# A change to a kernel

A Trainium2 kernel in Tile for eight cores. Each change is traced through the code before it is run; then its result is given, and at the end why.

## The inputs

From the reference program:

~~~python
D_MODEL = 1024
BATCH = 1
SEQ = 1024
DEPTH = 1
EXPAND = 2
D_MIX = EXPAND * D_MODEL
HEAD_DIM = 64
D_SSD = D_MIX // 2
D_SB = D_MIX - D_SSD
N_SSD_HEADS = D_SSD // HEAD_DIM
N_SB_HEADS = D_SB // HEAD_DIM
SSD_GROUPS = 2
SSD_STATE = 128
CONV_WIDTH = 4
D_CONV = D_SSD + 2 * SSD_GROUPS * SSD_STATE
SSD_CHUNK = 128
SB_BLOCK = 128
D_FF = -(-8 * D_MODEL // (3 * 256)) * 256
N_MOD = 6
EPS = 1e-6
IN_SPLITS = [int(s) for s in np.cumsum([D_SSD, D_CONV, N_SSD_HEADS, D_SB, D_SB])]
D_IN_PROJ = IN_SPLITS[-1] + D_SB
kernel_name = "hymba_ssd_stickbreaking_adaln_block"
_drawn_inputs = setup_float32
def setup_float32(seed: int = 0) -> dict:
    key = jax.random.key(0)
    ks = jax.random.split(key, 24)
    f32 = jnp.float32
    nrm = lambda k, shape, s: jax.random.normal(k, shape, f32) * s
    dt0 = jnp.exp(jax.random.uniform(ks[8], (DEPTH, N_SSD_HEADS), f32,
                                     float(np.log(1e-3)), float(np.log(1e-1))))
    dt_bias = dt0 + jnp.log(-jnp.expm1(-dt0))
    return {
        "x": nrm(ks[0], (BATCH, SEQ, D_MODEL), 1.0),
        "c": nrm(ks[1], (BATCH, D_MODEL), 1.0),
        "w_ada": nrm(ks[2], (DEPTH, D_MODEL, N_MOD * D_MODEL), 0.5 * D_MODEL ** -0.5),
        "b_ada": nrm(ks[3], (DEPTH, N_MOD * D_MODEL), 0.01),
        "norm1_w": 1.0 + nrm(ks[4], (DEPTH, D_MODEL), 0.02),
        "w_in": nrm(ks[5], (DEPTH, D_MODEL, D_IN_PROJ), D_MODEL ** -0.5),
        "conv_w": nrm(ks[6], (DEPTH, CONV_WIDTH, D_CONV), CONV_WIDTH ** -0.5),
        "conv_b": nrm(ks[7], (DEPTH, D_CONV), 0.01),
        "dt_bias": dt_bias,
        "a_log": jnp.log(jax.random.uniform(ks[9], (DEPTH, N_SSD_HEADS), f32, 1.0, 16.0)),
        "d_skip": 1.0 + nrm(ks[10], (DEPTH, N_SSD_HEADS), 0.02),
        "ssd_norm_w": 1.0 + nrm(ks[11], (DEPTH, D_SSD), 0.02),
        "q_norm_w": 1.0 + nrm(ks[12], (DEPTH, HEAD_DIM), 0.02),
        "k_norm_w": 1.0 + nrm(ks[13], (DEPTH, HEAD_DIM), 0.02),
        "w_out": nrm(ks[14], (DEPTH, D_MIX, D_MODEL), D_MIX ** -0.5),
        "norm2_w": 1.0 + nrm(ks[15], (DEPTH, D_MODEL), 0.02),
        "w_gate": nrm(ks[16], (DEPTH, D_MODEL, D_FF), D_MODEL ** -0.5),
        "w_up": nrm(ks[17], (DEPTH, D_MODEL, D_FF), D_MODEL ** -0.5),
        "w_down": nrm(ks[18], (DEPTH, D_FF, D_MODEL), D_FF ** -0.5),
    }
def setup_float32(seed=0):
    import zlib
    import numpy as np
    out = dict(_drawn_inputs(seed))
    spreads = {}
    factors = {'b_ada': 4.602,
     'norm1_w': 8.0,
     'conv_b': 47.218,
     'd_skip': 64.0,
     'ssd_norm_w': 24.376,
     'q_norm_w': 8.0,
     'k_norm_w': 8.0,
     'norm2_w': 8.0}
    for name, (base, spread) in spreads.items():
        noise = np.random.default_rng([zlib.crc32(name.encode()), seed]).standard_normal(out[name].shape)
        drawn = base * np.exp(spread * noise) if base else spread * noise
        out[name] = __import__('jax').numpy.asarray(drawn.astype(out[name].dtype))
    for name, factor in factors.items():
        out[name] = (out[name] * factor).astype(out[name].dtype)
    return out
def setup_inputs():
    return {k: jnp.asarray(v).astype(jnp.bfloat16) for k, v in setup_float32(0).items()}
~~~

## The kernel

This version passes the check below. Parts that the changes do not touch are left out, as marked.

~~~python
from concourse import mybir
import concourse.bass as bass
import contextlib
F = mybir.dt.float32
B = mybir.dt.bfloat16
A = mybir.ActivationFunctionType
O = mybir.AluOpType
AX = mybir.AxisListType
RG = [list(range(8))]
MESH = ("core_a", "core_b", "hbm")
EPS = 1e-6
def input_shard_spec():
    return {
        "c": (None, MESH),
        "w_ada": (None, MESH, None),
        "dt_bias": (None, MESH),
        "a_log": (None, MESH),
        "d_skip": (None, MESH),
    }
def rev(ap):
    (ps, pn), (s, n) = ap.ap
    return bass.AP(ap.tensor, ap.offset + s * (n - 1), [[ps, pn], [-s, n]])
def kernel(tc, ins, outs):
    nc = tc.nc
    out = outs[0]
    sy, ac, ve, gp, pe = nc.sync, nc.scalar, nc.vector, nc.gpsimd, nc.tensor
    x = ins["x"][0]
    w_in = ins["w_in"][0]
    w_ada = ins["w_ada"][0]
    hs = lambda half: slice(half * 512, (half + 1) * 512)
    NOSYNC = mybir.DependencyInfo(mybir.DependencyClass.NoSync, mybir.DependencyReason.DATA)
    SYNC = mybir.DependencyInfo(mybir.DependencyClass.Sync, mybir.DependencyReason.DATA)
    SETOF = {A.Sigmoid: "sig", A.Softplus: "sp", A.Exp: "exp", A.Silu: "silu"}
    def preload(func):
        act(tiny[:], cs[:], func)
    phase = {"set": None, "cur": [], "prev": []}
    def act(dst, src, func, **kw):
        i = ac.activation(dst, src, func, **kw)
        s = SETOF[func]
        if s != phase["set"]:
            phase["set"], phase["prev"], phase["cur"] = s, phase["cur"], []
        for nm in phase["prev"]:
            tc.add_manual_dep(i.ins, nm, NOSYNC, reason="table order")
        phase["cur"].append(i.ins.name)
        return i
    stream = []
    def chunk(dst, src, depth=3):
        i = sy.dma_start(out=dst, in_=src)
        if len(stream) >= depth:
            tc.add_manual_dep(i.ins, stream[-depth], SYNC, reason="paced weight stream")
        stream.append(i.ins.name)
    es = contextlib.ExitStack()
    cst = es.enter_context(tc.sbuf_pool(name="cst", bufs=1))
    xpp = es.enter_context(tc.sbuf_pool(name="xpp", bufs=1, side="right"))
    frcm = tc.sbuf_pool(name="front", bufs=1, side="right")
    frp = frcm.__enter__()
    early = tc.sbuf_pool(name="early", bufs=1, side="right")
    ea = early.__enter__()
    ident = cst.tile([128, 128], B, name="ident")
    gp.memset(ident[:], 0.0)
    gp.affine_select(out=ident[:], in_=ident[:], pattern=[[1, 128]], compare_op=O.not_equal, fill=1.0,
                     base=0, channel_multiplier=-1)
    mhalf = cst.tile([128, 16], F, name="mhalf")
    gp.memset(mhalf[:], -0.5)
    warm = cst.tile([128, 512], B, name="warm")
    ve.memset(warm[:], 0.0)
    alog = cst.tile([128, 2], B, name="alog")
    cw = cst.tile([128, 1], B, name="c_col")
    sy.dma_start(out=cw[:], in_=ins["c"][0].rearrange("(p o) -> p o", o=1))
    xp = [xpp.tile([128, 2, 1024], B, name=f"xp{i}", tag="xp", bufs=4) for i in range(4)]
    xt = [xp[i // 2][:, i % 2, :] for i in range(8)]
    def xload(i):
        return sy.dma_start(out=xp[i][:], in_=x[i * 256:(i + 1) * 256, :].rearrange("(n p) d -> p n d", p=128))
    sy.dma_start(out=alog[:], in_=ins["a_log"][0].partition_broadcast(128))
    xload(0)
    wa1 = ea.tile([128, 2048], B, name="wa1")
# ... lines 77 to 82 left out
    cols = {"k": 3600 + pid * 128, "q": 2576 + pid * 128, "v": 4624 + pid * 128,
            "x": 1024 + pid * 128, "B": 2048 + g * 128, "C": 2304 + g * 128, "z": pid * 128}
    def wcols(c0, n=128):
        return w_in[:, bass.ds(c0, n)].rearrange("(k p) d -> p k d", p=128)
    def wload(n):
        wt[n] = ea.tile([128, 8, 128], B, name="w_" + n)
        return sy.dma_start(out=wt[n][:], in_=wcols(cols[n]))
    rows = ea.tile([128, 128], B, name="rows")
    ve.memset(rows[:], 0.0)
    rows2 = ea.tile([128, 128], B, name="rows2")
# ... lines 93 to 96 left out
    dtb = cst.tile([128, 2], B, name="dtb")
    dsk = cst.tile([128, 1], B, name="dsk")
    ones = cst.tile([128, 128], B, name="ones")
    ve.memset(ones[:], 1.0)
    U = cst.tile([128, 128], B, name="U")
    gp.affine_select(out=U[:], in_=ones[:], pattern=[[1, 128]], compare_op=O.is_ge, fill=0.0,
                     base=0, channel_multiplier=-1)
    mneg = cst.tile([128, 128], B, name="mneg")
    gp.memset(mneg[:], 0.0)
    gp.affine_select(out=mneg[:], in_=mneg[:], pattern=[[1, 128]], compare_op=O.is_ge, fill=-1e30,
                     base=0, channel_multiplier=-1)
    hb = cst.tile([128, 2], B, name="hb")
# ... lines 109 to 111 left out
    ps = es.enter_context(tc.psum_pool(name="ps", bufs=1))
    cnt = [0]
    def pt(tag, shape=(128, 512), dt=F, bufs=1):
        cnt[0] += 1
        return ps.tile(list(shape), dt, tag=tag, name=f"{tag}_{cnt[0]}", bufs=bufs)
    mmt = lambda: pt("mm", bufs=2)
    lgt = lambda dt=F: pt("lg", (128, 1024), dt, bufs=2)
    tpt = lambda: pt("tp", (128, 1024), B)
    avt = lambda: pt("av")
# ... lines 121 to 123 left out
    cs = cst.tile([128, 1], F, name="cs")
    tiny = cst.tile([128, 1], F, name="tiny")
    act(cs[:], cw[:], A.Exp, scale=-1.0)
    ve.tensor_scalar(out=cs[:], in0=cs[:], scalar1=1.0, scalar2=None, op0=O.add)
    ve.reciprocal(cs[:], cs[:])
    aa = cst.tile([128, 2], F, name="aa")
    act(aa[:], alog[:], A.Exp)
    csf = cst.tile([128, 1], F, name="csf")
    ve.tensor_tensor(out=csf[:], in0=cs[:], in1=cw[:], op=O.mult)
    csil = cst.tile([128, 2], B, name="csil")
    ve.tensor_copy(csil[:, 0:1], csf[:])
    ve.tensor_tensor(out=csil[:, 1:2], in0=csf[:], in1=csil[:, 0:1], op=O.subtract)
    def mods(wa, n, nm):
        mp = avt()
        for j in range(n):
            pe.matmul(mp[:, 2 * j:2 * j + 2], lhsT=wa[j // 8][:, (j % 8) * 128:(j % 8 + 1) * 128], rhs=csil[:], start=True, stop=True)
        mine = cst.tile([128, n], F, name="mine" + nm)
        last = ve.tensor_reduce(out=mine[:], in_=mp[:, 0:2 * n].rearrange("p (j t) -> p j t", t=2), axis=AX.X, op=O.add)
        every = cst.tile([128, 8, n], F, name="every" + nm)
        with tc.collective(replica_groups=RG, shared_outs=[every[:]], sems=1) as cc:
            (recv,) = cc.sems
            inc = cc.remote_dma_broadcast_einops(every[:], mine[:], remote_sem=recv, repeat="R p f -> S p R f")
            cc.wait_inc(recv, inc, acquire=[every[:]])
        return last, every
    def modsum(every, n, nm):
        md = cst.tile([128, n], F, name="md" + nm)
        ve.tensor_reduce(out=md[:], in_=every[:].rearrange("p r j -> p j r"), axis=AX.X, op=O.add)
        return md
    ss = cst.tile([128, 8], F, name="ss")
    rs = cst.tile([128, 8], F, name="rs")
    rsh = cst.tile([128, 8], B, name="rsh")
    dg = ea.tile([128, 8, 128], B, name="dg")
    junk = ea.tile([128, 2, 1024], B, name="junk")
    def invsqrt(dst, src, n, scale, eps=EPS):
        ve.tensor_scalar(out=dst, in0=src, scalar1=scale, scalar2=eps, op0=O.mult, op1=O.add)
        gp.tensor_tensor(out=dst, in0=dst, in1=mhalf[:, 0:n], op=O.pow)
    def xnorm(i0, both=False):
        ac.activation(junk[:, 1, :], xt[i0], A.Square, accum_out=ss[:, i0:i0 + 1])
        if both:
            ac.activation(junk[:, 0, :], xt[i0 + 1], A.Square, accum_out=ss[:, i0 + 1:i0 + 2])
        else:
            ve.scalar_tensor_tensor(out=junk[:, 0, :], in0=xt[i0 + 1], scalar=1.0, in1=xt[i0 + 1], op0=O.mult,
                                    op1=O.mult, accum_out=ss[:, i0 + 1:i0 + 2])
        sl = slice(i0, i0 + 2)
        invsqrt(rs[:, sl], ss[:, sl], 2, 1.0 / 1024)
        if not both:
            diagrs(i0)
    def diagrs(i0):
        for i in (i0, i0 + 1):
            ve.tensor_scalar(out=dg[:, i, :], in0=ident[:], scalar1=rs[:, i:i + 1], scalar2=None, op0=O.mult)
    hT = ea.tile([128, 8, 1024], B, name="hT")
    def xtrans(half, dst):
        for j in range(4):
            i = half * 4 + j
            for k in dst:
                pe.matmul(dst[k][:, j * 128:(j + 1) * 128], lhsT=xt[i][:, k * 128:(k + 1) * 128], rhs=dg[:, i, :],
                          start=True, stop=True)
    def xtk(half, dst):
        for k in dst:
            for j in range(4):
                i = half * 4 + j
                pe.matmul(dst[k][:, j * 128:(j + 1) * 128], lhsT=xt[i][:, k * 128:(k + 1) * 128], rhs=dg[:, i, :],
                          start=True, stop=True)
    def evac(half, dst):
        for k in dst:
            if k in (2, 3, 5, 7):
                ve.tensor_scalar(out=hT[:, k, hs(half)], in0=dst[k], scalar1=a1[:, k:k + 1], scalar2=sh1[:, k:k + 1],
                                 op0=O.mult, op1=O.add)
            else:
                ac.activation(hT[:, k, hs(half)], dst[k], A.Identity, scale=a1[:, k:k + 1], bias=sh1[:, k:k + 1])
    def six():
        l0, l1 = lgt(), lgt()
        t0, v0 = pt("tp"), avt()
        return {0: l0[:, 0:512], 1: l0[:, 512:1024], 2: l1[:, 0:512], 3: l1[:, 512:1024], 4: t0[:], 5: v0[:]}
    xnorm(0)
    last, every1 = mods([wa1[:, 0:1024], wa1[:, 1024:2048]], 16, "1")
    i = xload(3)
    tc.add_manual_dep(i.ins, last.ins.name, SYNC, reason="exchange first")
    rp = tpt()
    pe.transpose(rp[:, 0:128], rows[:], ident[:])
    col1 = cst.tile([128, 56], F, name="col1")
    ve.tensor_copy(col1[:], rp[:, 0:56])
    wt["dt"] = ea.tile([128, 8, 2], B, name="w_dt")
    i = sy.dma_start(out=wt["dt"][:], in_=wcols(2560 + pid * 2, 2))
    tc.add_manual_dep(i.ins, last.ins.name, SYNC, reason="exchange first")
    for n in ("k", "q"):
        i = wload(n)
        tc.add_manual_dep(i.ins, last.ins.name, SYNC, reason="exchange first")
# ... lines 212 to 220 left out
    ET = mybir.EngineType
    fixed = tc.manual_schedule(engines={ET.PE, ET.Activation, ET.DVE})
    fixed.__enter__()
    md1 = modsum(every1, 16, "1")
    sh1 = cst.tile([128, 8], F, name="sh1")
    a1 = cst.tile([128, 8], F, name="a1")
    ve.tensor_tensor(out=sh1[:], in0=md1[:, 0:8], in1=col1[:, 0:8], op=O.add)
    ve.tensor_tensor(out=a1[:], in0=md1[:, 8:16], in1=col1[:, 8:16], op=O.add)
    ve.scalar_tensor_tensor(out=a1[:], in0=a1[:], scalar=1.0, in1=col1[:, 48:56], op0=O.add, op1=O.mult)
# ... lines 230 to 248 left out
    for i in range(2):
        t = xpp.tile([128, 2, 1024], B, name=f"wa2_{i}", tag="xp", bufs=4)
        sy.dma_start(out=t[:].rearrange("p a b -> p (a b)"), in_=w_ada[:, 2048 + i * 2048:4096 + i * 2048])
        wa2 += [t[:, 0, :], t[:, 1, :]]
    xown = cst.tile([128, 1024], B, name="xown")
    sy.dma_start(out=xown[:], in_=x[bass.ds(pid * 128, 128), :])
    wo = [cst.tile([128, 4, 1024], B, name=f"wo{i}", tag="wo", bufs=4) for i in range(4)]
# ... lines 256 to 258 left out
    mix = mixcm.__enter__()
    smask = mix.tile([128, 1024], B, name="smask")
    gp.memset(smask[:], 0.0)
    gp.affine_select(out=smask[:, 896:1024], in_=smask[:, 896:1024], pattern=[[-1, 128]],
                     compare_op=O.is_gt, fill=1.0, base=0, channel_multiplier=1)
    Ts = [frp.tile([128, 1025], F, name=f"T{i}") for i in range(3)]
    for t in Ts:
        gp.memset(t[:, 1024:1025], 1.0)
    def proj(n, half):
        p = mmt()
        for k in range(8):
            pe.matmul(p[:], lhsT=wt[n][:, k, :], rhs=hT[:, k, hs(half)], start=(k == 0), stop=(k == 7))
        return p
    ce2 = lambda t: t[:].rearrange("p (c e) -> p c e", e=2)
    bc3 = lambda t: t[:].unsqueeze(1).to_broadcast([128, 8, 2])
    dtr = cst.tile([128, 16], F, name="dtr")
    dtv = cst.tile([128, 16], F, name="dtv")
    adt = cst.tile([128, 16], F, name="adt")
    ah = cst.tile([128, 2, 16], B, name="ah")
    ahn = cst.tile([128, 2, 16], B, name="ahn")
    def timestep(dtp, t):
        if True:
            for k in range(8):
                pe.matmul(dtp[:, 2 * t:2 * t + 2], lhsT=hT[:, k, t * 128:(t + 1) * 128], rhs=wt["dt"][:, k, :],
                          start=(k == 0), stop=(k == 7))
        if t < 7:
            return
        ve.tensor_tensor(out=ce2(dtr), in0=dtp[:, 0:16].rearrange("p (c e) -> p c e", e=2), in1=bc3(dtb), op=O.add)
        act(dtv[:], dtr[:], A.Softplus)
    def adecay():
        ve.scalar_tensor_tensor(out=ce2(adt), in0=ce2(dtv), scalar=-1.0, in1=bc3(aa), op0=O.mult, op1=O.mult)
        ve.tensor_copy(ah[:, 0, :], adt[:])
        ve.tensor_tensor(out=ah[:, 1, :], in0=adt[:], in1=ah[:, 0, :], op=O.subtract)
        ve.tensor_scalar(out=ahn[:], in0=ah[:], scalar1=-1.0, scalar2=None, op0=O.mult)
    col = cst.tile([128, 128], F, name="col")
    qkw = cst.tile([128, 1], F, name="qkw")
    def columns():
        rp = tpt()
        pe.transpose(rp[:, 0:128], rows2[:], ident[:])
        ve.tensor_copy(col[:], rp[:, 0:128])
        ve.tensor_tensor(out=qkw[:], in0=col[:, 72:73], in1=col[:, 73:74], op=O.mult)
    khat = mix.tile([128, 1024], B, name="khat")
    qraw = mix.tile([128, 1024], B, name="qraw")
    kraw = mix.tile([128, 1024], B, name="kraw", tag="kraw")
    nrq = cst.tile([128, 16], F, name="nrq")
    sqs, rr = {}, {}
    def raw(nm, dst, half, eng=None, mid=None):
        p = mmt()
        for k in range(8):
            if mid:
                mid(k)
            pe.matmul(p[:], lhsT=wt[nm][:, k, :], rhs=hT[:, k, hs(half)], start=(k == 0), stop=(k == 7))
        return lambda: rawcopy(nm, dst, half, eng, p)
    def rawcopy(nm, dst, half, eng, p):
        if eng is ac:
            ac.copy(dst[:, hs(half)], p[:])
        else:
            ve.tensor_copy(dst[:, hs(half)], p[:])
        sq = mix.tile([128, 512], B, name="sq", tag="sq", bufs=2)
        if half:
            ac.activation(sq[:], p[:], A.Square)
        else:
            ve.tensor_tensor(out=sq[:], in0=dst[:, hs(half)], in1=dst[:, hs(half)], op=O.mult)
        sqs[nm, half] = sq
    def sums(nm, half):
        p = avt()
        sq = sqs[nm, half]
        for t in range(4):
            pe.matmul(p[:, 2 * t:2 * t + 2], lhsT=sq[:, t * 128:(t + 1) * 128], rhs=hb[:], start=True, stop=True)
        r = cst.tile([128, 8], F, name=f"r{nm}{half}")
        invsqrt(r[:], p[:, 0:8], 8, 1.0 / 64)
        rr[nm, half] = r
    khl = {}
    def ksplit(half):
        r = rr["k", half]
        rhl = khl[half] = cst.tile([128, 2, 8], B, name=f"rkhl{half}")
        ve.tensor_copy(rhl[:, 0, :], r[:])
        ve.tensor_tensor(out=rhl[:, 1, :], in0=r[:], in1=rhl[:, 0, :], op=O.subtract)
    def kscale(half):
        rhl = khl[half]
        p = pt("tp")
        for t in range(4):
            for u in range(2):
                for h in range(2):
                    pe.matmul(p[64 * h:64 * h + 64, t * 128:(t + 1) * 128],
                              lhsT=rhl[:, u, 2 * t + h:2 * t + h + 1].to_broadcast([128, 64]), rhs=ident[:],
                              start=(u == 0), stop=(u == 1))
        ve.scalar_tensor_tensor(out=khat[:, hs(half)], in0=kraw[:, hs(half)], scalar=qkw[:], in1=p[:],
                                op0=O.mult, op1=O.mult)
    def qscale(half):
        ve.tensor_scalar(out=nrq[:, 8 * half:8 * half + 8], in0=rr["q", half][:], scalar1=-0.125, scalar2=None,
                         op0=O.mult)
    nacs = cst.tile([128, 16], F, name="nacs")
    dst_ = cst.tile([128, 16], F, name="dst_")
    dec = cst.tile([128, 16], F, name="dec")
    def cums():
        acp = avt()
        for j, lt in enumerate((U, ones)):
            for t in range(2):
                pe.matmul(acp[:, 16 * j:16 * j + 16], lhsT=lt[:], rhs=ah[:, t, :], start=(t == 0), stop=(t == 1))
        ve.tensor_scalar(out=nacs[:], in0=acp[:, 0:16], scalar1=-1.0, scalar2=None, op0=O.mult)
        ve.tensor_tensor(out=dst_[:], in0=acp[:, 16:32], in1=nacs[:], op=O.add)
        ve.tensor_copy(dec[:], acp[:, 16:32])
    def cexps():
        act(dec[:], dec[:], A.Exp)
        act(dst_[:], dst_[:], A.Exp)
    E1 = mix.tile([128, 16, 128], B, name="E1")
    Ld = mix.tile([128, 16, 128], B, name="Ld")
# ... lines 367 to 380 left out
    def masked(pair):
        p = dps[pair]
        for q in range(2):
            q4 = 2 * pair + q
            o = p[:, q * 512:(q + 1) * 512]
            for t in range(2):
                pe.matmul(o, lhsT=U[:], rhs=ahn[:, t, q4 * 4:q4 * 4 + 4].unsqueeze(2).to_broadcast([128, 4, 128]),
                          start=False, stop=True, skip_group_check=True)
            pe.matmul(o, lhsT=ident[:], rhs=mneg[:].unsqueeze(1).to_broadcast([128, 4, 128]),
                      start=False, stop=True, skip_group_check=True)
    def lexp(pair):
        act(Ld[:, pair * 8:pair * 8 + 8, :], dps[pair][:].rearrange("p (j l) -> p j l", j=8), A.Exp)
    diag = mix.tile([128, 12, 128], B, name="diag")
    def diagonals():
        for j in range(12):
            ve.tensor_scalar(out=diag[:, j, :], in0=ident[:], scalar1=col[:, 75 + j:76 + j], scalar2=None, op0=O.mult)
    vt = mix.tile([128, 8, 128], B, name="vt")
    def vproj(hh):
        p = mmt()
        for t in range(4):
            tt = hh * 4 + t
            for k in range(8):
                pe.matmul(p[:, t * 128:(t + 1) * 128], lhsT=hT[:, k, tt * 128:(tt + 1) * 128], rhs=wt["v"][:, k, :],
                          start=(k == 0), stop=(k == 7))
        ac.copy(vt[:, hh * 4:hh * 4 + 4, :], p[:].rearrange("p (t d) -> p t d", t=4))
    us = {}
    def uproj(n, half):
        if half == 0:
            us[n] = mix.tile([128, 1028], B, name="u" + n, tag="u", bufs=3)
            gp.memset(us[n][:, 0:4], 0.0)
        p = proj(n, half)
        ac.copy(us[n][:, 4 + half * 512:4 + (half + 1) * 512], p[:])
    def a2a(src, nm):
        dst = cst.tile([128, 8, 128], B, name=nm)
        with tc.collective(replica_groups=RG, shared_outs=[dst[:]], sems=1) as cc:
            (recv,) = cc.sems
            inc = cc.remote_dma_broadcast_einops(dst[:], src[:], remote_sem=recv, rearrange="R p (S f) -> S p R f")
            cc.wait_inc(recv, inc, acquire=[dst[:]])
        return dst
    gm = cst.tile([128, 32], F, name="gm")
    a2 = cst.tile([128, 8], F, name="a2")
    g1, sh2, g2 = gm[:, 0:8], gm[:, 8:16], gm[:, 24:32]
    wgv = ins["w_gate"][0].rearrange("(k p) f -> p k f", p=128)
    wuv = ins["w_up"][0].rearrange("(k p) f -> p k f", p=128)
    wdv = ins["w_down"][0].rearrange("(k p) d -> p k d", p=128)
    groups = [(0, 4), (4, 4), (8, 4), (12, 4), (16, 4), (20, 2)]
    gu = {}
    wd = []
    wdk = lambda k: wd[0][:, k, :] if k < 8 else wd[1][:, k - 8, :]
    def load_gu(pool, i):
        f0, nf = groups[i]
        gu[i] = []
        for nm, v in (("g", wgv), ("u", wuv)):
            t = pool.tile([128, 8, nf * 128], B, name=f"w{nm}{i}")
            for c0 in range(0, nf * 128, 256):
                chunk(t[:, :, c0:c0 + 256], v[:, :, f0 * 128 + c0:f0 * 128 + c0 + 256])
            gu[i].append(lambda k, f, t=t: t[:, k, f * 128:(f + 1) * 128])
    def load_g0():
        gu[0] = []
        for nm, v in (("g", wgv), ("u", wuv)):
            ts = []
            for c in range(2):
                t = xpp.tile([128, 2, 1024], B, name=f"w{nm}0_{c}", tag="xp", bufs=4)
                t = t[:].rearrange("p a (b f) -> p (a b) f", f=256)
                chunk(t, v[:, :, c * 256:(c + 1) * 256])
                ts.append(t)
            gu[0].append(lambda k, f, ts=ts: ts[f // 2][:, k, (f % 2) * 128:(f % 2 + 1) * 128])
    def open_weights():
        wA = es.enter_context(tc.sbuf_pool(name="wA", bufs=1, side="right"))
        for i in range(1, 4):
            load_gu(wA, i)
        wd.append(wA.tile([128, 8, 1024], B, name="wd0"))
        for i in range(0, 8, 2):
            chunk(wd[0][:, i:i + 2, :], wdv[:, i:i + 2, :])
    oT = mix.tile([128, 1024], B, name="oT")
    ws, wTs, ti = {}, {}, [0]
    def front(qb):
        n = (qb + 1) * 128
        zp = [lgt() for _ in range(2)]
        for c0 in range(0, n, 512):
            c1 = min(n, c0 + 512)
            for h in range(2):
                hp = slice(64 * h, 64 * h + 64)
                pe.matmul(zp[h][:, c0:c1], lhsT=qraw[hp, qb * 128:(qb + 1) * 128], rhs=khat[hp, c0:c1],
                          start=True, stop=True)
        for h in range(2):
            sp = frp.tile([128, 1024], F, name="sp", tag="sp", bufs=4)
            T = Ts[ti[0] % 3]
            ti[0] += 1
            w = ws[qb, h] = mix.tile([128, n], B, name=f"w{qb}_{h}")
            o = 1024 - n
            act(sp[:, 0:n], zp[h][:, 0:n], A.Sigmoid, scale=nrq[:, 2 * qb + h:2 * qb + h + 1])
            ve.tensor_tensor_scan(out=rev(T[:, o:1024]), data0=rev(sp[:, 0:n]), data1=rev(smask[:, o:1024]),
                                  initial=1.0, op0=O.mult, op1=O.max)
            gp.tensor_tensor(out=w[:], in0=T[:, o + 1:1025], in1=T[:, o:1024], op=O.subtract)
    def turn(qb, late=True):
        n = (qb + 1) * 128
        if late:
            for h in range(2):
                w = ws[qb, h]
                wT = wTs[qb, h] = mix.tile([128, 1024], B, name="wT", tag="wT", bufs=4)
                tp = lgt(B)
                for kb in range(qb + 1):
                    pe.transpose(tp[:, kb * 128:(kb + 1) * 128], w[:, kb * 128:(kb + 1) * 128], ident[:])
                if h:
                    ve.tensor_copy(wT[:, 0:n], tp[:, 0:n])
                else:
                    ac.copy(wT[:, 0:n], tp[:, 0:n])
            return
        wT = mix.tile([128, 1024], B, name="wT", tag="wT", bufs=4)
        tp = tpt()
        for h in range(2):
            wTs[qb, h] = wT[:, 512 * h:512 * h + n]
            for kb in range(qb + 1):
                pe.transpose(tp[:, 512 * h + kb * 128:512 * h + (kb + 1) * 128], ws[qb, h][:, kb * 128:(kb + 1) * 128],
                             ident[:])
        two = lambda t: t[:].rearrange("p (h n) -> p h n", h=2)[:, :, 0:n]
        ac.copy(two(wT), two(tp))
    def values(qb):
        ap_ = avt()
        for h in range(2):
            for kb in range(qb + 1):
                pe.matmul(ap_[64 * h:64 * h + 64, 0:128], lhsT=vt[:, kb, 64 * h:64 * h + 64],
                          rhs=wTs[qb, h][:, kb * 128:(kb + 1) * 128], start=(kb == 0), stop=(kb == qb))
        ve.tensor_copy(oT[:, qb * 128:(qb + 1) * 128], ap_[:, 0:128])
    conv = {}
    zs = mix.tile([128, 1024], B, name="zs")
    def zproj(half):
        p = proj("z", half)
        ac.copy(zs[:, hs(half)], p[:])
    def convolve(j, half):
        n = "xBC"[j]
        if half == 0:
            conv[n] = mix.tile([128, 1024], B, name="cv" + n)
        p = mmt()
        for t in range(4):
            o = 1 + t + half * 512
            pe.matmul(p[:], lhsT=diag[:, 4 * j + t, :], rhs=us[n][:, o:o + 512], start=(t == 0), stop=(t == 3))
        act(conv[n][:, hs(half)], p[:], A.Silu, bias=col[:, 87 + j:88 + j])
    slot = lambda nm: mix.tile([128, 1028], B, name=nm, tag="u", bufs=3)[:, 0:1024].rearrange("p (c d) -> p c d", c=8)
    flat = lambda t: t.rearrange("p c d -> p (c d)")
    v8 = lambda t: t.rearrange("p (m d) -> p m d", d=64)
    sd = {}
    def natural(hh):
        if hh == 0:
            sd["xdt"], sd["x2"], sd["Bn"] = slot("xdt"), slot("x2"), slot("Bn")
        m8 = slice(hh * 8, hh * 8 + 8)
        tp = pt("mm", (128, 1024), B, bufs=2)
        for c in range(4):
            cc_ = hh * 4 + c
            pe.transpose(tp[:, c * 128:(c + 1) * 128], conv["x"][:, cc_ * 128:(cc_ + 1) * 128], ident[:])
        for c in range(4):
            cc_ = hh * 4 + c
            pe.transpose(tp[:, 512 + c * 128:512 + (c + 1) * 128], conv["B"][:, cc_ * 128:(cc_ + 1) * 128], ident[:])
        bc = lambda t: t[:, m8].unsqueeze(2).to_broadcast([128, 8, 64])
        ve.tensor_tensor(out=v8(flat(sd["xdt"])[:, hs(hh)]), in0=v8(tp[:, 0:512]), in1=bc(dtv), op=O.mult)
        ac.copy(flat(sd["Bn"])[:, hs(hh)], tp[:, 512:1024])
        gp.tensor_tensor(out=v8(flat(sd["x2"])[:, hs(hh)]), in0=v8(flat(sd["xdt"])[:, hs(hh)]), in1=bc(dst_), op=O.mult)
    S = mix.tile([128, 8, 128], F, name="S")
    Sb = mix.tile([128, 8, 128], B, name="Sb")
    gp.memset(S[:, 0, :], 0.0)
    def states(hh):
        p = mmt()
        for j in range(4):
            c = hh * 4 + j
            pe.matmul(p[:, j * 128:(j + 1) * 128], lhsT=sd["Bn"][:, c, :], rhs=sd["x2"][:, c, :], start=True, stop=True)
        for j in range(4):
            c = hh * 4 + j
            if c == 7:
                break
            for e in range(2):
                es_ = slice(64 * e, 64 * e + 64)
                ve.scalar_tensor_tensor(out=S[:, c + 1, es_], in0=S[:, c, es_], scalar=dec[:, 2 * c + e:2 * c + e + 1],
                                        in1=p[:, j * 128 + 64 * e:j * 128 + 64 * e + 64], op0=O.mult, op1=O.add)
        ac.copy(Sb[:, hh * 4:hh * 4 + 4, :], S[:, hh * 4:hh * 4 + 4, :])
    Ld4 = Ld[:].rearrange("p (c e) l -> p c e l", e=2)
    E14 = E1[:].rearrange("p (c e) l -> p c e l", e=2)
    def scores(hh):
        c4 = slice(hh * 4, hh * 4 + 4)
        p = mmt()
        for j in range(4):
            sl = slice((hh * 4 + j) * 128, (hh * 4 + j + 1) * 128)
            pe.matmul(p[:, j * 128:(j + 1) * 128], lhsT=conv["B"][:, sl], rhs=conv["C"][:, sl], start=True, stop=True)
        for e in range(2):
            ve.tensor_tensor(out=Ld4[:, c4, e, :], in0=p[:].rearrange("p (c l) -> p c l", c=4), in1=Ld4[:, c4, e, :],
                             op=O.mult)
    def cdecay():
        CT3 = conv["C"][:].rearrange("p (c l) -> p c l", c=8)
        gp.tensor_tensor(out=E14[:, :, 0, :], in0=CT3, in1=E14[:, :, 0, :], op=O.mult)
        ve.tensor_tensor(out=E14[:, :, 1, :], in0=CT3, in1=E14[:, :, 1, :], op=O.mult)
    def yout(hh):
        if hh == 0:
            sd["yT"] = mix.tile([128, 1024], B, name="yT", tag="kraw")
        yT = sd["yT"]
        p = mmt()
        for j in range(4):
            c = hh * 4 + j
            for e in range(2):
                es_ = slice(64 * e, 64 * e + 64)
                o = p[es_, j * 128:(j + 1) * 128]
                pe.matmul(o, lhsT=sd["xdt"][:, c, es_], rhs=Ld4[:, c, e, :], start=True, stop=False)
                pe.matmul(o, lhsT=Sb[:, c, es_], rhs=E14[:, c, e, :], start=False, stop=True)
        yt0 = mix.tile([128, 512], B, name="yt0", tag="sq", bufs=2)
        ve.scalar_tensor_tensor(out=yt0[:], in0=conv["x"][:, hs(hh)], scalar=dsk[:], in1=p[:], op0=O.mult, op1=O.add)
        ve.tensor_tensor(out=yT[:, hs(hh)], in0=yt0[:], in1=zs[:, hs(hh)], op=O.mult)
    d1 = six()
    xtk(1, d1)
    late = {6: lgt()[:, 0:512], 7: lgt()[:, 0:512]}
    evac(1, d1)
    dtp = avt()
    def mid1(k):
        if k == 4:
            xtk(1, late)
            evac(1, late)
        if k >= 4:
            timestep(dtp, k - 4)
    def mid2(k):
        if k in (1, 2, 3, 4):
            timestep(dtp, k + 3)
    f = raw("k", kraw, 0, ac, mid1)
    preload(A.Softplus)
    f()
    f = raw("q", qraw, 0, None, mid2)
    preload(A.Exp)
    adecay()
# ... lines 606 to 610 left out
    columns()
    sums("q", 0)
    ksplit(0)
    masked(0)
# ... lines 615 to 622 left out
    front(3)
    f = raw("k", kraw, 1, ac)
    f()
    front(2)
    f = raw("q", qraw, 1, ac)
    sums("k", 1)
    front(1)
    f()
    vproj(0)
    sums("q", 1)
    ksplit(1)
    front(0)
    kscale(1)
    qscale(1)
    front(7)
    front(6)
    _, every2 = mods(wa2, 32, "2")
    vproj(1)
    load_g0()
    uproj("x", 0)
    front(5)
    uproj("x", 1)
    uproj("B", 0)
    front(4)
    uproj("B", 1)
    uproj("C", 0)
    uproj("C", 1)
    preload(A.Silu)
    zproj(0)
    zproj(1)
    early.__exit__(None, None, None)
    frcm.__exit__(None, None, None)
    open_weights()
    convolve(0, 0)
    convolve(0, 1)
    turn(3, False)
    convolve(1, 0)
    convolve(1, 1)
    natural(0)
    values(3)
    turn(2, False)
    natural(1)
    convolve(2, 0)
    convolve(2, 1)
    values(2)
    states(0)
    turn(1, False)
    act(zs[:], zs[:], A.Silu)
    scores(0)
    states(1)
    values(1)
    cdecay()
    turn(7)
    scores(1)
    yout(0)
    yout(1)
    Y = a2a(sd["yT"], "Yall")
    turn(6)
    values(7)
    turn(5)
    values(6)
    turn(4)
    values(5)
    turn(0)
    values(4)
    values(0)
    md2 = modsum(every2, 32, "2")
    ve.tensor_tensor(out=gm[:], in0=md2[:], in1=col1[:, 16:48], op=O.add)
    ve.scalar_tensor_tensor(out=a2[:], in0=gm[:, 16:24], scalar=1.0, in1=col[:, 56:64], op0=O.add, op1=O.mult)
    fixed.__exit__(None, None, None)
    Os = a2a(oT, "Oall")
    def rbcast(r, n, nm):
        rhl = cst.tile([128, 2, n], B, name="hl" + nm)
        ve.tensor_copy(rhl[:, 0, :], r[:])
        ve.tensor_tensor(out=rhl[:, 1, :], in0=r[:], in1=rhl[:, 0, :], op=O.subtract)
        p = avt()
        for j in range(n):
            for u in range(2):
                pe.matmul(p[:, j * 128:(j + 1) * 128], lhsT=rhl[:, u, j:j + 1].to_broadcast([128, 128]), rhs=ident[:],
                          start=(u == 0), stop=(u == 1))
        return p
    ysq = mix.tile([128, 1028], B, name="ysq", tag="u", bufs=3)[:, 0:1024].rearrange("p (c d) -> p c d", c=8)
    ac.activation(ysq, Y[:], A.Square)
    gnp = avt()
    for gg in range(2):
        for r in range(4):
            pe.matmul(gnp[:, gg:gg + 1], lhsT=ysq[:, 4 * gg + r, :], rhs=ones[:, 0:1], start=(r == 0), stop=(r == 3))
    gr = cst.tile([128, 2], F, name="gr")
    invsqrt(gr[:], gnp[:, 0:2], 2, 1.0 / 512)
    grb = rbcast(gr, 2, "g")
    Yn = cst.tile([128, 8, 128], B, name="Yn")
    for r in range(8):
        ve.scalar_tensor_tensor(out=Yn[:, r, :], in0=Y[:, r, :], scalar=col[:, 64 + r:65 + r], in1=grb[:, (r // 4) * 128:(r // 4 + 1) * 128],
                                op0=O.mult, op1=O.mult)
    mps = [mmt(), mmt()]
    def out_proj(src, k0, each=None):
        for dd in range(8):
            for k in range(8):
                pe.matmul(mps[dd // 4][:, (dd % 4) * 128:(dd % 4 + 1) * 128],
                          lhsT=wo[(k0 + k) // 4][:, k % 4, dd * 128:(dd + 1) * 128], rhs=src[:, k, :],
                          start=(k0 == 0 and k == 0 and dd % 4 == 0), stop=(k0 == 8 and k == 7), skip_group_check=True)
            if each:
                each(dd)
    out_proj(Yn, 0)
    mixcm.__exit__(None, None, None)
    fin = es.enter_context(tc.sbuf_pool(name="fin", bufs=1))
    xoT = fin.tile([128, 8, 128], B, name="xoT")
    tpx = tpt()
    for k in range(8):
        pe.transpose(tpx[:, k * 128:(k + 1) * 128], xown[:, k * 128:(k + 1) * 128], ident[:])
    ac.copy(xoT[:].rearrange("p k t -> p (k t)"), tpx[:])
    for i in (4, 5):
        load_gu(fin, i)
    wd.append(fin.tile([128, 14, 1024], B, name="wd1"))
    for i in range(0, 14, 2):
        chunk(wd[1][:, i:i + 2, :], wdv[:, 8 + i:10 + i, :])
    x1 = fin.tile([128, 8, 128], F, name="x1")
    x1q = fin.tile([128, 8, 128], B, name="x1q")
    def residual(dd):
        ve.scalar_tensor_tensor(out=x1[:, dd, :], in0=mps[dd // 4][:, (dd % 4) * 128:(dd % 4 + 1) * 128],
                                scalar=g1[:, dd:dd + 1], in1=xoT[:, dd, :], op0=O.mult, op1=O.add)
        ac.activation(x1q[:, dd, :], x1[:, dd, :], A.Square)
    out_proj(Os, 8, residual)
    sp2 = avt()
    for k in range(8):
        pe.matmul(sp2[:, 0:1], lhsT=x1q[:, k, :], rhs=ones[:, 0:1], start=(k == 0), stop=(k == 7))
    r2 = fin.tile([128, 1], F, name="r2")
    invsqrt(r2[:], sp2[:, 0:1], 1, 1.0 / 1024)
    r2b = rbcast(r2, 1, "r2")
    h2 = fin.tile([128, 8, 128], B, name="h2")
    for k in range(8):
        h2f = fin.tile([128, 128], F, name="h2f", tag="h2f", bufs=3)
        ve.scalar_tensor_tensor(out=h2f[:], in0=x1[:, k, :], scalar=a2[:, k:k + 1], in1=r2b[:, 0:128],
                                op0=O.mult, op1=O.mult)
        ac.activation(h2[:, k, :], h2f[:], A.Identity, bias=sh2[:, k:k + 1])
    actT = fin.tile([128, 22, 128], B, name="actT")
    for i, (f0, nf) in enumerate(groups):
# ... lines 760 to 765 left out
        sg = fin.tile([128, 512], F, name="sgl", tag="sgl", bufs=2)
        act(sg[:, 0:nf * 128], pp[:, 0:nf * 128], A.Silu)
        ve.tensor_tensor(out=actT[:, f0:f0 + nf, :].rearrange("p f t -> p (f t)"), in0=pp[:, 512:512 + nf * 128],
                         in1=sg[:, 0:nf * 128], op=O.mult)
    ov = out[0].rearrange("(n p) d -> p n d", p=128)
    for dq in range(4):
        mp = mmt()
        tpo = tpt()
        for d in range(2):
# ... lines 775 to 778 left out
            x2o = fin.tile([128, 128], B, name="x2o", tag="x2o", bufs=2)
# ... lines 780 to 782 left out
        res = fin.tile([128, 256], B, name=f"res{dq}")
        ve.tensor_copy(res[:], tpo[:, 0:256])
        ogt = cst.tile([128, 4, 1024], B, name=f"og{dq}", tag="wo", bufs=4)
# ... lines 786 to 793 left out
~~~

## The check

Each version is built for the chip and then run in the instruction-level simulator with its race detector on. The run must end, and the outputs must be finite and agree with the reference within bounds. A version can fail by a data race, a semaphore race, a deadlock, NaN or inf, wrong values, a read of memory that it has not written, or a refusal by the build. The simulator fills memory that was never written with NaN and refuses most reads of bytes that still belong to an earlier tile. Tile gives a tile its slot at its first write; tiles of one tag take their slots in the order in which the code first writes them, while other ready work may be reordered; a deadlock over slots is found when the kernel is built.

## Change 1, to the kernel above

~~~diff
--- before.py
+++ after.py
@@ -44,11 +44,18 @@
         phase["cur"].append(i.ins.name)
         return i
     stream = []
-    def chunk(dst, src, depth=3):
+    def chunk(dst, src, depth=3, after=None):
         i = sy.dma_start(out=dst, in_=src)
         if len(stream) >= depth:
             tc.add_manual_dep(i.ins, stream[-depth], SYNC, reason="paced weight stream")
+        if after:
+            tc.add_manual_dep(i.ins, after.ins.name, SYNC, reason="exchange first")
         stream.append(i.ins.name)
+    jobs = []
+    def pump(n=99, after=None):
+        for _ in range(min(n, len(jobs))):
+            chunk(*jobs.pop(0), after=after)
+            after = None
     es = contextlib.ExitStack()
     cst = es.enter_context(tc.sbuf_pool(name="cst", bufs=1))
     xpp = es.enter_context(tc.sbuf_pool(name="xpp", bufs=1, side="right"))
@@ -153,7 +160,8 @@
     rs = cst.tile([128, 8], F, name="rs")
     rsh = cst.tile([128, 8], B, name="rsh")
     dg = ea.tile([128, 8, 128], B, name="dg")
-    junk = ea.tile([128, 2, 1024], B, name="junk")
+    hT = ea.tile([128, 8, 1024], B, name="hT")
+    junk = hT[:, 6:8, :]
     def invsqrt(dst, src, n, scale, eps=EPS):
         ve.tensor_scalar(out=dst, in0=src, scalar1=scale, scalar2=eps, op0=O.mult, op1=O.add)
         gp.tensor_tensor(out=dst, in0=dst, in1=mhalf[:, 0:n], op=O.pow)
@@ -171,7 +179,6 @@
     def diagrs(i0):
         for i in (i0, i0 + 1):
             ve.tensor_scalar(out=dg[:, i, :], in0=ident[:], scalar1=rs[:, i:i + 1], scalar2=None, op0=O.mult)
-    hT = ea.tile([128, 8, 1024], B, name="hT")
     def xtrans(half, dst):
         for j in range(4):
             i = half * 4 + j
@@ -297,8 +304,8 @@
         pe.transpose(rp[:, 0:128], rows2[:], ident[:])
         ve.tensor_copy(col[:], rp[:, 0:128])
         ve.tensor_tensor(out=qkw[:], in0=col[:, 72:73], in1=col[:, 73:74], op=O.mult)
-    khat = mix.tile([128, 1024], B, name="khat")
-    qraw = mix.tile([128, 1024], B, name="qraw")
+    khat = mix.tile([128, 1024], B, name="khat", tag="khat")
+    qraw = mix.tile([128, 1024], B, name="qraw", tag="qraw")
     kraw = mix.tile([128, 1024], B, name="kraw", tag="kraw")
     nrq = cst.tile([128, 16], F, name="nrq")
     sqs, rr = {}, {}
@@ -433,7 +440,7 @@
         for nm, v in (("g", wgv), ("u", wuv)):
             t = pool.tile([128, 8, nf * 128], B, name=f"w{nm}{i}")
             for c0 in range(0, nf * 128, 256):
-                chunk(t[:, :, c0:c0 + 256], v[:, :, f0 * 128 + c0:f0 * 128 + c0 + 256])
+                jobs.append((t[:, :, c0:c0 + 256], v[:, :, f0 * 128 + c0:f0 * 128 + c0 + 256]))
             gu[i].append(lambda k, f, t=t: t[:, k, f * 128:(f + 1) * 128])
     def load_g0():
         gu[0] = []
@@ -451,7 +458,7 @@
             load_gu(wA, i)
         wd.append(wA.tile([128, 8, 1024], B, name="wd0"))
         for i in range(0, 8, 2):
-            chunk(wd[0][:, i:i + 2, :], wdv[:, i:i + 2, :])
+            jobs.append((wd[0][:, i:i + 2, :], wdv[:, i:i + 2, :]))
     oT = mix.tile([128, 1024], B, name="oT")
     ws, wTs, ti = {}, {}, [0]
     def front(qb):
@@ -502,12 +509,16 @@
             for kb in range(qb + 1):
                 pe.matmul(ap_[64 * h:64 * h + 64, 0:128], lhsT=vt[:, kb, 64 * h:64 * h + 64],
                           rhs=wTs[qb, h][:, kb * 128:(kb + 1) * 128], start=(kb == 0), stop=(kb == qb))
-        ve.tensor_copy(oT[:, qb * 128:(qb + 1) * 128], ap_[:, 0:128])
+        sd["olast"] = ve.tensor_copy(oT[:, qb * 128:(qb + 1) * 128], ap_[:, 0:128])
     conv = {}
+    def scale_wo():
+        for k in range(8):
+            ve.tensor_scalar(out=wo[k // 4][:, k % 4, :], in0=wo[k // 4][:, k % 4, :], scalar1=col[:, 64 + k:65 + k],
+                             scalar2=None, op0=O.mult)
     zs = mix.tile([128, 1024], B, name="zs")
     def zproj(half):
         p = proj("z", half)
-        ac.copy(zs[:, hs(half)], p[:])
+        act(zs[:, hs(half)], p[:], A.Silu)
     def convolve(j, half):
         n = "xBC"[j]
         if half == 0:
@@ -518,12 +529,13 @@
             pe.matmul(p[:], lhsT=diag[:, 4 * j + t, :], rhs=us[n][:, o:o + 512], start=(t == 0), stop=(t == 3))
         act(conv[n][:, hs(half)], p[:], A.Silu, bias=col[:, 87 + j:88 + j])
     slot = lambda nm: mix.tile([128, 1028], B, name=nm, tag="u", bufs=3)[:, 0:1024].rearrange("p (c d) -> p c d", c=8)
+    old = lambda nm, tag: mix.tile([128, 1024], B, name=nm, tag=tag)[:].rearrange("p (c d) -> p c d", c=8)
     flat = lambda t: t.rearrange("p c d -> p (c d)")
     v8 = lambda t: t.rearrange("p (m d) -> p m d", d=64)
     sd = {}
     def natural(hh):
         if hh == 0:
-            sd["xdt"], sd["x2"], sd["Bn"] = slot("xdt"), slot("x2"), slot("Bn")
+            sd["xdt"], sd["x2"], sd["Bn"] = slot("xdt"), old("x2", "qraw"), old("Bn", "khat")
         m8 = slice(hh * 8, hh * 8 + 8)
         tp = pt("mm", (128, 1024), B, bufs=2)
         for c in range(4):
@@ -539,11 +551,12 @@
     S = mix.tile([128, 8, 128], F, name="S")
     Sb = mix.tile([128, 8, 128], B, name="Sb")
     gp.memset(S[:, 0, :], 0.0)
+    def statemm():
+        q = sd["stp"] = lgt()
+        for c in range(8):
+            pe.matmul(q[:, c * 128:(c + 1) * 128], lhsT=sd["Bn"][:, c, :], rhs=sd["x2"][:, c, :], start=True, stop=True)
     def states(hh):
-        p = mmt()
-        for j in range(4):
-            c = hh * 4 + j
-            pe.matmul(p[:, j * 128:(j + 1) * 128], lhsT=sd["Bn"][:, c, :], rhs=sd["x2"][:, c, :], start=True, stop=True)
+        p = sd["stp"][:, hs(hh)]
         for j in range(4):
             c = hh * 4 + j
             if c == 7:
@@ -555,19 +568,21 @@
         ac.copy(Sb[:, hh * 4:hh * 4 + 4, :], S[:, hh * 4:hh * 4 + 4, :])
     Ld4 = Ld[:].rearrange("p (c e) l -> p c e l", e=2)
     E14 = E1[:].rearrange("p (c e) l -> p c e l", e=2)
+    def scoremm():
+        q = sd["scp"] = lgt()
+        for c in range(8):
+            sl = slice(c * 128, (c + 1) * 128)
+            pe.matmul(q[:, sl], lhsT=conv["B"][:, sl], rhs=conv["C"][:, sl], start=True, stop=True)
     def scores(hh):
         c4 = slice(hh * 4, hh * 4 + 4)
-        p = mmt()
-        for j in range(4):
-            sl = slice((hh * 4 + j) * 128, (hh * 4 + j + 1) * 128)
-            pe.matmul(p[:, j * 128:(j + 1) * 128], lhsT=conv["B"][:, sl], rhs=conv["C"][:, sl], start=True, stop=True)
         for e in range(2):
-            ve.tensor_tensor(out=Ld4[:, c4, e, :], in0=p[:].rearrange("p (c l) -> p c l", c=4), in1=Ld4[:, c4, e, :],
-                             op=O.mult)
-    def cdecay():
+            ve.tensor_tensor(out=Ld4[:, c4, e, :], in0=sd["scp"][:, hs(hh)].rearrange("p (c l) -> p c l", c=4),
+                             in1=Ld4[:, c4, e, :], op=O.mult)
+    def cdecay(hh):
+        c4 = slice(hh * 4, hh * 4 + 4)
         CT3 = conv["C"][:].rearrange("p (c l) -> p c l", c=8)
-        gp.tensor_tensor(out=E14[:, :, 0, :], in0=CT3, in1=E14[:, :, 0, :], op=O.mult)
-        ve.tensor_tensor(out=E14[:, :, 1, :], in0=CT3, in1=E14[:, :, 1, :], op=O.mult)
+        gp.tensor_tensor(out=E14[:, c4, 0, :], in0=CT3[:, c4], in1=E14[:, c4, 0, :], op=O.mult)
+        ve.tensor_tensor(out=E14[:, c4, 1, :], in0=CT3[:, c4], in1=E14[:, c4, 1, :], op=O.mult)
     def yout(hh):
         if hh == 0:
             sd["yT"] = mix.tile([128, 1024], B, name="yT", tag="kraw")
@@ -582,7 +597,17 @@
                 pe.matmul(o, lhsT=Sb[:, c, es_], rhs=E14[:, c, e, :], start=False, stop=True)
         yt0 = mix.tile([128, 512], B, name="yt0", tag="sq", bufs=2)
         ve.scalar_tensor_tensor(out=yt0[:], in0=conv["x"][:, hs(hh)], scalar=dsk[:], in1=p[:], op0=O.mult, op1=O.add)
-        ve.tensor_tensor(out=yT[:, hs(hh)], in0=yt0[:], in1=zs[:, hs(hh)], op=O.mult)
+        sd["last"] = ve.tensor_tensor(out=yT[:, hs(hh)], in0=yt0[:], in1=zs[:, hs(hh)], op=O.mult)
+    def rbcast(r, n, nm):
+        rhl = cst.tile([128, 2, n], B, name="hl" + nm)
+        ve.tensor_copy(rhl[:, 0, :], r[:])
+        ve.tensor_tensor(out=rhl[:, 1, :], in0=r[:], in1=rhl[:, 0, :], op=O.subtract)
+        p = avt()
+        for j in range(n):
+            for u in range(2):
+                pe.matmul(p[:, j * 128:(j + 1) * 128], lhsT=rhl[:, u, j:j + 1].to_broadcast([128, 128]), rhs=ident[:],
+                          start=(u == 0), stop=(u == 1))
+        return p
     d1 = six()
     xtk(1, d1)
     late = {6: lgt()[:, 0:512], 7: lgt()[:, 0:512]}
@@ -624,8 +649,7 @@
     f = raw("k", kraw, 1, ac)
     f()
     front(2)
-    f = raw("q", qraw, 1, ac)
-    sums("k", 1)
+    f = raw("q", qraw, 1, ac, lambda k: sums("k", 1) if k == 6 else None)
     front(1)
     f()
     vproj(0)
@@ -633,90 +657,91 @@
     ksplit(1)
     front(0)
     kscale(1)
+    vproj(1)
     qscale(1)
     front(7)
+    uproj("x", 0)
     front(6)
     _, every2 = mods(wa2, 32, "2")
-    vproj(1)
     load_g0()
-    uproj("x", 0)
+    uproj("x", 1)
     front(5)
-    uproj("x", 1)
     uproj("B", 0)
+    uproj("B", 1)
     front(4)
-    uproj("B", 1)
     uproj("C", 0)
     uproj("C", 1)
     preload(A.Silu)
+    convolve(0, 0)
+    convolve(0, 1)
+    scale_wo()
+    convolve(1, 0)
+    convolve(1, 1)
+    natural(0)
+    convolve(2, 0)
+    convolve(2, 1)
+    natural(1)
+    statemm()
+    scoremm()
+    states(0)
     zproj(0)
+    cdecay(0)
+    scores(0)
+    states(1)
     zproj(1)
+    scores(1)
+    cdecay(1)
     early.__exit__(None, None, None)
     frcm.__exit__(None, None, None)
     open_weights()
-    convolve(0, 0)
-    convolve(0, 1)
+    pump(3)
     turn(3, False)
-    convolve(1, 0)
-    convolve(1, 1)
-    natural(0)
+    yout(0)
     values(3)
     turn(2, False)
-    natural(1)
-    convolve(2, 0)
-    convolve(2, 1)
-    values(2)
-    states(0)
-    turn(1, False)
-    act(zs[:], zs[:], A.Silu)
-    scores(0)
-    states(1)
-    values(1)
-    cdecay()
-    turn(7)
-    scores(1)
-    yout(0)
     yout(1)
     Y = a2a(sd["yT"], "Yall")
+    pump(5, sd["last"])
+    turn(7)
+    values(2)
     turn(6)
+    turn(1, False)
     values(7)
-    turn(5)
-    values(6)
-    turn(4)
-    values(5)
-    turn(0)
-    values(4)
-    values(0)
     md2 = modsum(every2, 32, "2")
     ve.tensor_tensor(out=gm[:], in0=md2[:], in1=col1[:, 16:48], op=O.add)
     ve.scalar_tensor_tensor(out=a2[:], in0=gm[:, 16:24], scalar=1.0, in1=col[:, 56:64], op0=O.add, op1=O.mult)
-    fixed.__exit__(None, None, None)
-    Os = a2a(oT, "Oall")
-    def rbcast(r, n, nm):
-        rhl = cst.tile([128, 2, n], B, name="hl" + nm)
-        ve.tensor_copy(rhl[:, 0, :], r[:])
-        ve.tensor_tensor(out=rhl[:, 1, :], in0=r[:], in1=rhl[:, 0, :], op=O.subtract)
-        p = avt()
-        for j in range(n):
-            for u in range(2):
-                pe.matmul(p[:, j * 128:(j + 1) * 128], lhsT=rhl[:, u, j:j + 1].to_broadcast([128, 128]), rhs=ident[:],
-                          start=(u == 0), stop=(u == 1))
-        return p
+    turn(5)
+    values(6)
     ysq = mix.tile([128, 1028], B, name="ysq", tag="u", bufs=3)[:, 0:1024].rearrange("p (c d) -> p c d", c=8)
     ac.activation(ysq, Y[:], A.Square)
+    turn(4)
+    values(1)
     gnp = avt()
     for gg in range(2):
         for r in range(4):
             pe.matmul(gnp[:, gg:gg + 1], lhsT=ysq[:, 4 * gg + r, :], rhs=ones[:, 0:1], start=(r == 0), stop=(r == 3))
     gr = cst.tile([128, 2], F, name="gr")
     invsqrt(gr[:], gnp[:, 0:2], 2, 1.0 / 512)
+    values(5)
+    turn(0)
     grb = rbcast(gr, 2, "g")
     Yn = cst.tile([128, 8, 128], B, name="Yn")
-    for r in range(8):
-        ve.scalar_tensor_tensor(out=Yn[:, r, :], in0=Y[:, r, :], scalar=col[:, 64 + r:65 + r], in1=grb[:, (r // 4) * 128:(r // 4 + 1) * 128],
-                                op0=O.mult, op1=O.mult)
+    for gg in range(2):
+        ve.tensor_tensor(out=Yn[:, 4 * gg:4 * gg + 4, :], in0=Y[:, 4 * gg:4 * gg + 4, :],
+                         in1=grb[:, gg * 128:(gg + 1) * 128].unsqueeze(1).to_broadcast([128, 4, 128]), op=O.mult)
+    values(4)
+    values(0)
+    xoT = cst.tile([128, 8, 128], B, name="xoT")
+    tpx = tpt()
+    for k in range(8):
+        pe.transpose(tpx[:, k * 128:(k + 1) * 128], xown[:, k * 128:(k + 1) * 128], ident[:])
+    ac.copy(xoT[:].rearrange("p k t -> p (k t)"), tpx[:])
+    fixed.__exit__(None, None, None)
+    Os = a2a(oT, "Oall")
+    pump(99, sd["olast"])
     mps = [mmt(), mmt()]
     def out_proj(src, k0, each=None):
-        for dd in range(8):
+        for dd in (0, 4, 1, 5, 2, 6, 3, 7):
             for k in range(8):
                 pe.matmul(mps[dd // 4][:, (dd % 4) * 128:(dd % 4 + 1) * 128],
                           lhsT=wo[(k0 + k) // 4][:, k % 4, dd * 128:(dd + 1) * 128], rhs=src[:, k, :],
@@ -726,16 +751,12 @@
     out_proj(Yn, 0)
     mixcm.__exit__(None, None, None)
     fin = es.enter_context(tc.sbuf_pool(name="fin", bufs=1))
-    xoT = fin.tile([128, 8, 128], B, name="xoT")
-    tpx = tpt()
-    for k in range(8):
-        pe.transpose(tpx[:, k * 128:(k + 1) * 128], xown[:, k * 128:(k + 1) * 128], ident[:])
-    ac.copy(xoT[:].rearrange("p k t -> p (k t)"), tpx[:])
     for i in (4, 5):
         load_gu(fin, i)
     wd.append(fin.tile([128, 14, 1024], B, name="wd1"))
     for i in range(0, 14, 2):
-        chunk(wd[1][:, i:i + 2, :], wdv[:, 8 + i:10 + i, :])
+        jobs.append((wd[1][:, i:i + 2, :], wdv[:, 8 + i:10 + i, :]))
+    pump()
     x1 = fin.tile([128, 8, 128], F, name="x1")
     x1q = fin.tile([128, 8, 128], B, name="x1q")
     def residual(dd):
~~~

### Trace

1. Hunks in order.
 - `chunk` gains `after`; `jobs`/`pump` queue DMA chunks.
 - `junk` becomes `hT[:, 6:8, :]`, and `hT` is declared earlier.
 - `khat`, `qraw` get tags. `load_gu` and wd0 append to `jobs`.
 - `values` records `olast`. `scale_wo` scales wo[0..1] in place by col 64..71. `zproj` applies Silu.
 - `x2`, `Bn` move to tags "qraw", "khat".
 - `statemm` and `scoremm` use one lg tile each; `cdecay` is halved; `yout` records `last`; `rbcast` moves up.
 - The main sequence is reordered, Yn loses its norm weight, `xoT` goes to cst, the dd order alternates, and the wd1 jobs are pumped.

2. Weight stream. Groups 1, 2, 3 give 4 chunks each (12), and wd0 gives 4, so 16 jobs. `pump(3)`, `pump(5, ...)`, `pump(99, ...)` take 3+5+8. The fin part adds 4+2+7 = 13, drained by `pump()`. Is any weight read unloaded? No: every job leaves before the feed-forward loop. `load_g0` still calls `chunk` directly. The SYNC edges point to yout(1)'s and values(0)'s DVE writes, which wait on no later chunk.

3. `junk` in `hT`. xnorm writes `junk[:, 0, :]` and `junk[:, 1, :]`, that is hT rows 6 and 7, full 1024 columns. Does a later xnorm overwrite evacuated columns of rows 6 and 7? evac needs a1 and sh1, formed after `md1 = modsum(every1, 16, "1")`. For half 1, `xtk(1, d1)` needs dg for x tiles 4..7, so every xnorm precedes `evac(1, late)`. For half 0, the calls to xnorm(2), (4), (6) and evac(0) are in left-out lines; their order is not guessed. Tile orders the overlapping writes, so only values could suffer. This stays a residual risk.

4. Tags qraw and khat. Last readers are the QK matmuls of `front(4)`. First writers of x2 (GpSimd) and Bn (`ac.copy`) are in natural(0), later in the code. The slot release covers them. xdt needs a "u" slot after ux, uB, uC: ux's last reads are convolve(0,0..1), earlier on the PE. ysq is the fifth "u" tile; uB was finished by convolve(1,1).

5. `sums("k", 1)` at k == 6 of the q accumulation. It reads sq["k",1], written in the `f()` before front(2). It writes the av bank, while the open group is in an mm bank; the Trainium skill states that a start matmul clears bits only in its own 2 KiB bank, so the q sum survives.

6. `statemm` and `scoremm`. Each takes one of the two lg slots, freed by front(4)'s sigmoids. Each matmul writes 128 fp32 columns, four to a bank, with start and stop, so nothing accumulates. No lgt occurs until turn(7), after states(1) and scores(1) on DVE. States 0..3 write S[1..4], 4..6 write S[5..7], c == 7 breaks. Sb halves are copied after each. One PSUM input per DVE instruction, legal.

7. cdecay, scores, yout. `E14[:, c4, 0, :]` and `CT3[:, c4]` are both [128,4,128]. Both halves precede yout(0). zs is written by both zproj calls before yout reads it, and the old second Silu is gone, so Silu is applied once. Table order: `preload(A.Silu)` precedes and no Exp or Sigmoid follows.

8. early and front exits. hT and wt reads end with zproj(1); sp and T end with front(4). Both come before the exits, so wA reuses memory after tracked releases.

9. wT, 4 slots. turn(3) #1, turn(2) #2, turn(7) #3 and #4. values(3) and values(2) free 1 and 2; turn(6) takes #5 and #6. turn(1) needs #7 while #3 and #4 wait for values(7), which stands later. Deadlock? The first write of #7 is `ac.copy(two(wT), two(tp))` on ACT. PE only transposes into tp and goes on to values(7), whose wT were written earlier and whose av slot was freed by values(2)'s copy. #3 is released; ACT goes on.

10. turn(5): #8 by ACT takes the other freed slot; #9 by DVE waits for values(6) matmuls. PE reaches them after turn(5)'s transposes; av was freed by values(7)'s copy, ahead of turn(5)'s copy on DVE. turn(4): #10 takes the remaining slot, #11 on DVE waits for values(1), which reads #7, needs av from values(6)'s copy, and that copy is earlier on DVE. turn(0)'s pair follows values(5), which frees two. No cycle.

11. av order: values(1), gnp, values(5), grb, values(4), values(0). gnp is read by invsqrt on DVE before values(5)'s copy; grb by Yn before values(4)'s copy. Each release precedes the next need. ACT waits at ysq for the Y exchange, whose sources are yT on all cores, finished before; no core's yT depends on that wait.

12. Norm weight. Formerly `scalar=col[:, 64 + r:65 + r]` scaled Yn[p, r]; the out projection contracts over p with wo chunk k = r. Now wo[k // 4][:, k % 4, :] is scaled by the same column, once, for k 0..7, leaving the Os half alone. The only difference is one bf16 rounding. The wo loads are in left-out lines, but Tile orders them before DVE's read. The new Yn has in0 Y [128,4,128] in SBUF and in1 a PSUM broadcast, legal.

13. out_proj order 0, 4, 1, 5, ... The start flag is true at dd 0 and dd 4 with k 0, the first matmul in each bank. dd 1 finds cleared bits and overwrites; later ones add. By the skill's account of PSUM, clearing happens only once per bank, so no partial sum is lost in the second pass. Residual reads of a bank and PE writes to it are serialised by Tile.

14. Space. ea loses 4 KiB, cst gains 2 KiB for xoT, and fin loses the same 2 KiB. In the wA phase 48 + 16 = 64 KiB stands where front plus the old early held about 28 + 41 KiB, so the extra 2 KiB remains under the old peak. PSUM is unchanged: 2 + 4 + 1 + 1 banks.

15. Weighing. No printed line yields a fault. The riskiest new accesses are the wT rotation, closed because `values(7)`, `values(6)` and `values(1)` on PE never wait for the blocked copies, and `junk` over hT, closed for half 1 by the dg dependence but only plausibly for half 0. A pass is expected.

Verdict before the run: it passes the check (chance of passing: 80 in 100).

### Result

The version passed the check.

## Why change 1 passed

A near version deadlocked:

~~~text
concourse.bass_interp.DeadlockException: Deadlock detected!
Tile av_91_1462 (needed by I-1463, InstMatmult from kernel.py::510) is waiting for a slot of tag 'av' of pool 'ps' (bufs=1); all of that tag's slots are held by av_90_1457.
If the tiles on a line above must be live at the same time, raise bufs= for their tag or give some of them another tag.
Core 0, ins I-1464, InstMatmult from kernel.py::510 deadlocked waiting for instruction I-1463, InstMatmult from kernel.py::510 to start in instruction I-1464
Core 0, ins I-1465, InstMatmult from kernel.py::510 deadlocked waiting for instruction I-1464, InstMatmult from kernel.py::510 to start in instruction I-1465
[cut]
~~~

From that version to this one:

~~~diff
--- before.py
+++ after.py
@@ -726,10 +726,10 @@
     turn(0)
     grb = rbcast(gr, 2, "g")
-    values(4)
-    values(0)
     Yn = cst.tile([128, 8, 128], B, name="Yn")
     for gg in range(2):
         ve.tensor_tensor(out=Yn[:, 4 * gg:4 * gg + 4, :], in0=Y[:, 4 * gg:4 * gg + 4, :],
                          in1=grb[:, gg * 128:(gg + 1) * 128].unsqueeze(1).to_broadcast([128, 4, 128]), op=O.mult)
+    values(4)
+    values(0)
     xoT = cst.tile([128, 8, 128], B, name="xoT")
     tpx = tpt()
~~~

The easiest place to break is the single PSUM slot of `av`: `avt = lambda: pt("av")` leaves `bufs=1`. `rbcast` returns a tile of that tag, here `grb`. The two `ve.tensor_tensor` instructions that write `Yn` are its only readers.

These lines stand inside `fixed`, which covers PE, Activation and DVE, so DVE keeps the written order. In the passing version `Yn` is written before `values(4)`. DVE reads `grb`, the slot is released, and the matmuls of `values(4)` can take it. Their `ve.tensor_copy` into `oT` comes later on DVE.

The near version wrote `values(4)` and `values(0)` first. The first matmul of `values(4)` then waited for the slot of `grb`. The `Yn` instructions that would free it stood behind the `tensor_copy` of `values(4)` on DVE, and that copy waited for those matmuls. The message fits: `av_91_1462` waits for a slot of `av` held by `av_90_1457`. The message also names `kernel.py::510`, which by the diff's line count is the `pe.matmul` of `values`, and the four numbers between 1457 and 1462 fit the four matmuls of `rbcast` for `grb`. With the lines that differ, this makes them the tiles of `values(4)` and `grb`.

The rule comes from the message and the code: with one slot, every read of a tile must come, in a fixed engine order, before any instruction that needs the next tile of that tag.

On a chip. No chip run of this version is shown, and a pass in the simulator leaves that open.

The trace in hindsight. The forecast was right. Step 11 decided it: "grb by Yn before values(4)'s copy".

One statement is too strong. Step 15 says `values(7)`, `values(6)` and `values(1)` "never wait for the blocked copies". `values(1)` reads wT #7, whose own copy in `turn(1)` is blocked until `values(7)`. It also needs the `av` slot freed by the copy of `values(6)`, which stands on DVE behind the blocked copy of wT #9 in `turn(5)`. No cycle follows, because `values(7)`, which unblocks #7, and `values(6)`, which unblocks #9, are earlier on PE. Step 15 also ranks the wT rotation and `junk` as riskiest and leaves out `av`.

Step 3 (half 0) and the `wo` loads of step 12 rested on left-out lines. The pass settles both doubts for the simulator, and also the space total of step 14.

To carry over. When work is interleaved inside a manual schedule around a one-slot PSUM tag, check that the last read of each tile is written before the first instruction on that engine that depends on the tag's next tile.
